# A change to a kernel

A Trainium2 kernel in raw Bass. Each change is traced through the code before it is run; then its result is given, and at the end why.

## The inputs

From the reference program:

~~~python
D_MODEL = 1024
BATCH = 1
SEQ = 512
DEPTH = 1
N_MEM = 256
GDN_HEADS = 8
GDN_DK = 128
GDN_DV = 128
GDN_KW = GDN_HEADS * GDN_DK
GDN_VW = GDN_HEADS * GDN_DV
SHORT_CONV = 4
CHUNK = 64
CONV_CH = D_MODEL
CONV_WIDTH = 31
XATTN_HEADS = 4
XATTN_HD = D_MODEL // XATTN_HEADS
D_FF = 2816
QKV_W = 2 * GDN_KW + GDN_VW
IN_SIZES = (QKV_W, GDN_VW, GDN_HEADS, GDN_HEADS, 2 * CONV_CH, 2 * D_MODEL)
IN_WIDTH = QKV_W + GDN_VW + 2 * GDN_HEADS + 2 * CONV_CH + 2 * D_MODEL
DN_ALPHA = (2 * DEPTH) ** 0.25
DN_BETA = (8 * DEPTH) ** -0.25
LN_EPS = 1e-5
RMS_EPS = 1e-6
_first_inputs = first_inputs
_narrow_inputs = first_inputs
HEAD_DIM = 64
RET_HEADS = 8
NSA_HEADS = 8
NSA_KV_HEADS = 2
NSA_GROUP = NSA_HEADS // NSA_KV_HEADS
D_RET = RET_HEADS * HEAD_DIM
D_NSA = NSA_HEADS * HEAD_DIM
D_MIX = D_RET + D_NSA
D_KV = NSA_KV_HEADS * HEAD_DIM
N_BRANCH = 3
RET_CHUNK = 128
ROPE_THETA = 10000.0
CMP_BLOCK = 32
CMP_STRIDE = 16
CMP_HIDDEN = 256
SLC_BLOCK = 64
SLC_TOPK = 16
EPS = 1e-6
def setup_inputs(seed=0):
    out = dict(first_inputs(seed))
    for name, value in second_inputs(seed + 1).items():
        if name != "x":
            out[name + "_2"] = value
    for name, value in third_inputs(seed + 2).items():
        if name != "x":
            out[name + "_3"] = value
    return out
def setup_inputs(seed=0):
    import zlib
    import numpy as np
    out = dict(_drawn_inputs(seed))
    spreads = {}
    factors = {'b_gate_3': 8.0}
    for name, (base, spread) in spreads.items():
        noise = np.random.default_rng([zlib.crc32(name.encode()), seed]).standard_normal(out[name].shape)
        drawn = base * np.exp(spread * noise) if base else spread * noise
        out[name] = __import__('jax').numpy.asarray(drawn.astype(out[name].dtype))
    for name, factor in factors.items():
        out[name] = (out[name] * factor).astype(out[name].dtype)
    return out
~~~

## The kernel

This version passes the check below. Parts that the changes do not touch are left out, as marked.

~~~python
import numpy as np
import concourse.bass as bass
from concourse import mybir
F32 = mybir.dt.float32
F32R = mybir.dt.float32r
ACT = mybir.ActivationFunctionType
ALU = mybir.AluOpType
AX = mybir.AxisListType
P = 128
T = 512
D = 1024
KC = D // P
NT = T // P
DFF = 2816
FC = DFF // P
N_MEM = 256
ALPHA = 2.0 ** 0.25
LN_EPS = 1e-5
RMS_EPS = 1e-6
# ... lines 20 to 22 left out
CHUNK = 64
# ... lines 24 to 27 left out
HD = 64
# ... lines 29 to 36 left out
MLA_QK = 96
# ... lines 38 to 70 left out
        self.sem, self.base, self.pending, self.times = sem, 0, 0, 1
    def at(self, n):
        return n + self.base
    def n(self, by=1, times=1):
        self.pending += by * times
        return by
# ... lines 77 to 80 left out
        at = (nc.sbuf_base + 63) // 64 * 64
# ... lines 82 to 90 left out
        self.pair = place("pair_scratch", [P, 2 * KC, T], F32, at)
        at += 2 * KC * T * 4
        self.A = place("arena", [P, 56, T], F32, at)
# ... lines 94 to 103 left out
        self.small = place("small", [P, 1184], F32, at)
        at += 1184 * 4
        assert at <= nc.sbuf_usable_end
        self.ps = nc.alloc_psum_tensor("psum", [P, 8, 512], F32)
    def s(self, name):
        if name not in self.signals:
            self.signals[name] = Signal(self.nc.alloc_semaphore(name))
        return self.signals[name]
    def eps(self, value):
        return self.vec("eps", {LN_EPS: 0, RMS_EPS: 1, 1.0: 2, 64 * RMS_EPS: 3}[value])
    def mat(self, name):
        return self.mats[:, MAT[name], :]
    def block_mask(self, name):
        at = BLOCKS.index(name)
# ... lines 118 to 129 left out
    pairs = (n - peeled - 2) // 2
    done = peeled
# ... lines 132 to 140 left out
def stream_load(K, sp, name, between=None):
# ... lines 142 to 159 left out
def stream_split_lo(K, pool, name, after=None, ahead=False):
# ... lines 161 to 174 left out
def stream_act(K, act, name, evac=None, unroll=False, first=None, ahead=False):
# ... lines 176 to 185 left out
def stream_dve(K, dve, name, evac, unroll=False):
    tile_loop(dve, name, lambda t, g, uses, slot, times: evac(t, g, slot, times), unroll)
def three_products(K, out, whi, wlo, xhi, xlo, start, stop):
    K.nc.tensor.matmul(out, whi, xhi, start=start, stop=False)
    K.nc.tensor.matmul(out, whi, xlo, start=False, stop=False)
    return K.nc.tensor.matmul(out, wlo, xhi, start=False, stop=stop)
def stream_pe(K, pe, name, n=T, t0=0, split=False, x=None, ready="x_split", mid=None, peeled=0):
    xhi, xlo = x or (K.xhi, K.xlo)
    free = [K.s("bank_free_0"), K.s("bank_free_1")]
    done = [K.s("first_done"), K.s("tile_done")]
# ... lines 196 to 254 left out
        self.K = K
# ... lines 256 to 258 left out
        K, s = self.K, self.K.s
# ... lines 260 to 267 left out
                act.wait_ge(s("x_back").sem, s("x_back").at(0))
# ... lines 269 to 271 left out
        K, s = self.K, self.K.s
# ... lines 273 to 278 left out
        split_chunks(self.K, dve, 0, own=2)
    def pe(self, pe):
        K, s = self.K, self.K.s
# ... lines 282 to 296 left out
    done, split = K.s("y_hi_done"), K.s("y_split")
# ... lines 298 to 302 left out
def split_chunks(K, dve, unit, n=KC, width=T, x=None, own=KC):
    s, other = K.s("x_hi_done"), K.s("x_hi_act")
    xhi, xlo = x or (K.xhi, K.xlo)
    units = unit if isinstance(unit, list) else [unit + c for c in range(n)]
# ... lines 307 to 319 left out
def cast_chunks(K, act, unit, own, width=T, x=None):
    s = K.s("x_hi_act")
    xhi, xlo = x or (K.xhi, K.xlo)
    units = unit if isinstance(unit, list) else [unit + c for c in range(KC)]
    for c in range(own, KC):
        K.nc.scalar.activation(xhi[:, c, :width], K.A[:, units[c], :width], ACT.Copy).then_inc(s.sem, s.n())
def phase_ffn_in(K, name, weight=0.5, norm=None):
# ... lines 327 to 336 left out
                sp.dma_start(K.small[:, 0:320], K.dram["small"]).then_inc(K.s("loaded").sem, 16)
# ... lines 338 to 382 left out
    whole = n - 4
# ... lines 384 to 440 left out
    def __init__(self, K, last, wait_chunk, squares, scratch, shift_bank, t0=0, alpha=ALPHA):
        self.K, self.last, self.wait_chunk, self.squares, self.t0, self.alpha = K, last, wait_chunk, squares, t0, alpha
# ... lines 443 to 459 left out
        K, s, v = self.K, self.K.s, self.K.nc.vector
# ... lines 461 to 480 left out
        K, s, v = self.K, self.K.s, self.K.nc.vector
# ... lines 482 to 492 left out
        K, s = self.K, self.K.s
# ... lines 494 to 498 left out
        K, s, mm = self.K, self.K.s, self.K.nc.tensor.matmul
# ... lines 500 to 524 left out
        K, s = self.K, self.K.s
# ... lines 526 to 546 left out
    slot, rows = g % 2, slice(8 * half, 8 * half + 8)
# ... lines 548 to 550 left out
    ins = K.nc.scalar.activation(K.whi[:, slot, rows, :], K.raw[:, slot, rows, :], ACT.Copy)
# ... lines 552 to 562 left out
    slot, rows = g % 2, slice(8 * half, 8 * half + 8)
    pool.wait_ge(K.s("hi_ready").sem, g + 1)
    ins = K.nc.gpsimd.tensor_tensor(K.wlo[:, slot, rows, :], K.raw[:, slot, rows, :], K.whi[:, slot, rows, :].bitcast(F32),
                                    ALU.subtract)
# ... lines 567 to 569 left out
    def __init__(self, K, g, b, split=True, hi="x_hi_done", done="x_split"):
        self.hi, self.done = hi, done
        self.K, self.g, self.b, self.split = K, g, b, split
    def act(self, act, chunks=range(KC)):
        K, s = self.K, self.K.s
# ... lines 575 to 581 left out
        K, s, v, early = self.K, self.K.s, self.K.nc.vector, ShiftNorm.EARLY
# ... lines 583 to 595 left out
        K, s = self.K, self.K.s
# ... lines 597 to 601 left out
class ConvNorm:
    MEAN, VAR, SHIFT, FACTOR = 4, 5, 6, 7
# ... lines 604 to 606 left out
        self.K = K
# ... lines 608 to 617 left out
        K, s, mm = self.K, self.K.s, self.K.nc.tensor.matmul
# ... lines 619 to 640 left out
        K, s = self.K, self.K.s
# ... lines 642 to 651 left out
        K, s = self.K, self.K.s
# ... lines 653 to 665 left out
        K, s = self.K, self.K.s
# ... lines 667 to 695 left out
        K, s = self.K, self.K.s
# ... lines 697 to 710 left out
        K, s, v = self.K, self.K.s, self.K.nc.vector
# ... lines 712 to 731 left out
def split_lows(K, pool, first_unit, also=None):
# ... lines 733 to 739 left out
    def __init__(self, K, src, g, b, func=ACT.Identity, split=True):
        self.K, self.src, self.g, self.b, self.func, self.split = K, src, g, b, func, split
    def act(self, act):
        K, s = self.K, self.K.s
# ... lines 744 to 754 left out
        K, s = self.K, self.K.s
# ... lines 756 to 761 left out
def phase_stream(K, label, names, pe=None, act=None, dve=None, load=None, load_next=None, pe_last=None, presplit=None, presplit_to=None, width=T,
                 norm=None, beside=None, shift=None, ahead=False, between=None):
# ... lines 764 to 886 left out
    done, kept, squared = s("long_done"), s("long_kept"), s("squared")
# ... lines 888 to 961 left out
        for _ in range(7 if t < 12 else 16):
# ... lines 963 to 979 left out
    gates = GdnGates(K)
# ... lines 981 to 985 left out
        self.K, self.by_token, self.a_in, self.b_in = K, K.ps[:, 6, 0:64], K.ps[:, 4, 0:32], K.ps[:, 4, 32:64]
    def f(self, at, n=32):
# ... lines 988 to 993 left out
        step = self.K.s("gates_dve")
# ... lines 995 to 997 left out
        K = self.K
        K.nc.vector.tensor_copy(self.f(AB, 64), self.by_token).then_inc(K.s("ab_copied").sem, K.s("ab_copied").n())
    def pe_start(self, pe):
        K, s = self.K, self.K.s
        pe.wait_ge(s("ab_copied").sem, s("ab_copied").at(0))
        values = self.f(AB, 64).rearrange("p (i x s) -> p s x i", x=GDN_HEADS, s=2)
        for side in range(2):
# ... lines 1005 to 1007 left out
                last = K.nc.tensor.matmul(out[:, r], K.mat("ident")[:, CHUNK * r:CHUNK * r + CHUNK], values[:, side],
                                          start=True, stop=True)
        last.then_inc(s("gates_turned").sem, s("gates_turned").n())
    def dve_first(self, dve):
        K, f, by_head, link, v = self.K, self.f, self.by_head, self.link, self.K.nc.vector
# ... lines 1013 to 1023 left out
        K, f, link, v = self.K, self.f, self.link, self.K.nc.vector
# ... lines 1025 to 1032 left out
        K, f, a = self.K, self.f, self.K.nc.scalar
        done, dve_done = K.s("gates_act"), K.s("gates_dve")
# ... lines 1035 to 1041 left out
        K, f, a = self.K, self.f, self.K.nc.scalar
        done, dve_done = K.s("gates_act"), K.s("gates_dve")
# ... lines 1044 to 1048 left out
        K = self.K
# ... lines 1050 to 1053 left out
def phase_head_norm(K, label, items, scratch, eps=RMS_EPS, after=None, store=False, source=None):
# ... lines 1055 to 1110 left out
    units = K.A[:, at + h - h % 2:at + h - h % 2 + 2, :]
# ... lines 1112 to 1115 left out
SIDES = [slice(0, CHUNK), slice(CHUNK, 2 * CHUNK)]
# ... lines 1117 to 1129 left out
    A, W = K.A, K.pair
# ... lines 1131 to 1149 left out
                nc.gpsimd.tensor_tensor(blocks_of(packed(K, UU, h)), over_blocks(K.block_mask("ident")), blocks_of(small_w(LEVEL, h)),
                                        ALU.subtract).then_inc(s("mat_u").sem, s("mat_u").n())
# ... lines 1152 to 1211 left out
            def products(h):
                if h >= 2:
                    pe.wait_ge(s("mat_mt").sem, s("mat_mt").at(h - 1))
                for n, at in ((2, KK), (3, QQ)):
                    for i in range(NT):
                        for side, rows in enumerate(SIDES):
                            t = half_tile(i, side)
                            last = nc.tensor.matmul(bank(h, n)[rows, piece(i)], A[:, KK + h, t], A[:, at + h, t], start=True, stop=True)
                last.then_inc(s("mat_prod").sem, s("mat_prod").n())
# ... lines 1221 to 1368 left out
def phase_gdn_scan(K):
# ... lines 1370 to 1390 left out
    TURNED = [0, 1, 4, 5, 6, 7]
# ... lines 1392 to 1654 left out
NMAX, SUMS, RSUM = 704, 708, 712
def phase_attention(K, label, heads, p_unit, pt_unit, load=None):
# ... lines 1657 to 1661 left out
    def br(y):
        h, b = groups[y]
        return heads[h]["branches"][b]
    def prob(x):
        return p_unit[0][:, p_unit[1] + x % 4, :]
    def turned(y, mt):
        return pt_unit[0][:, pt_unit[1] + 4 * (y % 2) + mt, :]
# ... lines 1669 to 1671 left out
    def out_bank(h, o):
        return 5 + (len(heads[h]["out"]) * h + o) % 3
    def col(at, x):
        return K.small[:, at + x % 4:at + x % 4 + 1]
    with nc.Block() as block:
# ... lines 1677 to 1681 left out
        def _(pe):
            def scores(x):
# ... lines 1684 to 1699 left out
            def product(y):
# ... lines 1701 to 1706 left out
                bl = blocks(y, NT - 1)
# ... lines 1708 to 1724 left out
        def _(dve):
            def before(x):
# ... lines 1727 to 1729 left out
                if br(y)["bias"]:
                    cols, bias = br(y)["bias"](i)
# ... lines 1732 to 1738 left out
            def after(x):
                y, i = items[x]
                w = br(y)["width"](i)
                step = s("att_dve")
                dve.wait_ge(s("att_exp").sem, s("att_exp").at(x + 1))
                nc.vector.reciprocal(col(RSUM, x), col(SUMS, x)).then_inc(step.sem, step.n())
                dve.wait_ge(step.sem, step.base + step.pending)
                if br(y)["gate"]:
                    nc.vector.tensor_tensor(col(RSUM, x), col(RSUM, x), br(y)["gate"](i), ALU.mult).then_inc(step.sem, step.n())
                    dve.wait_ge(step.sem, step.base + step.pending)
                if br(y)["mask"]:
                    last = nc.vector.scalar_tensor_tensor(prob(x)[:, :w], prob(x)[:, :w], col(RSUM, x), br(y)["mask"](i),
                                                          ALU.mult, ALU.mult)
                else:
                    last = nc.vector.tensor_scalar(prob(x)[:, :w], prob(x)[:, :w], col(RSUM, x), None, ALU.mult)
                last.then_inc(s("att_prob").sem, s("att_prob").n())
            def evacuate(y):
                h, b = groups[y]
                if b < len(heads[h]["branches"]) - 1:
                    return
                dve.wait_ge(s("att_pv").sem, s("att_pv").at(y + 1))
                for o, (rows, unit) in enumerate(heads[h]["out"]):
                    if "times" in heads[h]:
                        last = nc.vector.tensor_tensor(A[rows, unit, :], K.ps[rows, out_bank(h, o), :],
                                                       heads[h]["times"], ALU.mult)
                        continue
                    last = nc.vector.tensor_copy(A[rows, unit, :], K.ps[rows, out_bank(h, o), :])
                last.then_inc(s("att_out").sem, s("att_out").n())
# ... lines 1767 to 1781 left out
        def _(act):
            def exponential(x):
# ... lines 1784 to 1788 left out
                nc.scalar.activation(prob(x)[:, :w], K.ps[:, x % 3, :w], ACT.Exp, bias=col(NMAX, x),
                                     accum_out=col(SUMS, x)).then_inc(s("att_exp").sem, s("att_exp").n())
            def copy(x):
                y, i = items[x]
                bl = blocks(y, i)
                act.wait_ge(s("att_turned").sem, s("att_turned").at(x + 1))
                if i == 0 and y >= 2:
                    act.wait_ge(s("att_pv").sem, s("att_pv").at(y - 1))
                w = bl[-1][1]
                at = pt_unit[1] + 4 * (y % 2)
                nc.scalar.activation(pt_unit[0][:w, at:at + len(bl), P * i:P * i + P],
                                     K.ps[:w, 3 + x % 2, :P * len(bl)].rearrange("p (m c) -> p m c", c=P),
                                     ACT.Copy).then_inc(s("att_copied").sem, s("att_copied").n())
# ... lines 1802 to 1810 left out
PMAX, PSUMS, PRSUM = 728, 736, 744
class FillTiles:
    BANK = 7
    STEPS = 2
# ... lines 1815 to 1822 left out
    def load(self, sp):
# ... lines 1824 to 1828 left out
    def products(self, pe, x, part):
        K, s = self.K, self.K.s
        for piece, slot in enumerate(self.slots):
            if slot != (x, part):
                continue
            f, step = piece // self.STEPS, piece % self.STEPS
            g, j = self.first + f // 2, f % 2
            if step == 0:
                if j == 0:
                    pe.wait_ge(s("lo_ready").sem, g + 1)
                if f >= 1:
                    pe.wait_ge(s("fill_taken").sem, s("fill_taken").at(f))
            for k in range(KC // self.STEPS * step, KC // self.STEPS * (step + 1)):
                last = three_products(K, K.ps[:, self.BANK, :], K.whi[:, g % 2, 8 * j + k, :], K.wlo[:, g % 2, 8 * j + k, :],
                                      K.xhi[:, k, :], K.xlo[:, k, :], k == 0, k == KC - 1)
            if step == self.STEPS - 1:
                last.then_inc(s(("first_done", "tile_done")[j]).sem, 1)
# ... lines 1846 to 1857 left out
    def gate(self, dve, x):
        s = self.K.s
        for f in range(self.halves):
            if self.gate_half and self.gated_at[f] == x:
# ... lines 1862 to 1868 stand in the diff
    for c in range(len(pairs)):
        branches = range(len(pairs[c]["branches"]))
# ... lines 1871 to 1888 stand in the diff
        return K.small[:, at + 8 * (items[x][0] % 2):at + 8 * (items[x][0] % 2) + 8]
    def rows_of_eight(ap, x):
        return ap.rearrange("p (u n) -> p u n", n=br(x)["width"](0))
    def by_side(ap, x):
        return ap.rearrange("p s (i n) -> p s i n", i=NT)
    def scored(x):
        return K.ps[:, scores_bank(x):scores_bank(x) + 2, :wide(x) // 2]
    def weighted(x):
        return prob(x)[:, 0, :wide(x)].rearrange("p (s n) -> p s n", s=2)
    def width(x):
        return br(x)["width"](items[x][1])
# ... lines 1900 to 1902 left out
    def prob(x):
        at = p_unit[1] + 2 * (x % 3)
        return p_unit[0][:, at:at + 2, :]
    def turned(x):
        if is_whole(x):
            return A[:, whole_units[items[x][0] % 2]:whole_units[items[x][0] % 2] + 2, :]
        at = pt_unit[1][x % 2]
        return pt_unit[0][:, at:at + 2, :]
# ... lines 1911 to 1918 stand in the diff
        @block.sync
        def _(sp):
            if load:
                load(sp)
            if x_back:
                sp.dma_start(A[:, 0:8, :], K.dram["keep_x"]).then_inc(s("x_back").sem, s("x_back").n(16))
            if fill:
                fill.load(sp)
            if x_back:
                sp.wait_ge(s("x_back").sem, s("x_back").at(16))
# ... lines 1929 to 1933 left out
        def _(pe):
            def scores(x):
                if x >= 2:
                    pe.wait_ge(s("att_exp").sem, s("att_exp").at(x - 1))
# ... lines 1938 to 1945 left out
                w = width(x)
                for side in range(2):
                    q, k = br(x)["scores"](items[x][1], side)
# ... lines 1949 to 1955 stand in the diff
                    p = rows_of_eight(prob(x)[:, 0, :wide(x)], x)
                    for i in range(NT):
                        for side in range(2):
                            last = nc.tensor.transpose(K.ps[:p.shape[2], 4 + side, P * i:P * i + P], p[:, NT * side + i, :], K.mat("ident"))
                    last.then_inc(s("att_turned").sem, s("att_turned").n())
                    return
                for side in range(2):
                    for m, w in blocks(x):
                        last = nc.tensor.transpose(K.ps[:w, 4 + side, P * m:P * m + P], prob(x)[:, side, P * m:P * m + w],
# ... lines 1965 to 1989 stand in the diff
            if fill:
                fill.products(pe, -1, 2)
            for x in range(n):
                turn(x)
                if fill:
# ... lines 1995 to 2005 left out
        def _(dve):
            def before(x):
                i, b = items[x][1], scores_bank(x)
                dve.wait_ge(s("att_scores").sem, s("att_scores").at(x + 1))
                if is_whole(x):
                    step, out, peak = s("att_bias"), by_side(scored(x), x), eight(WMAX, x).rearrange("p (s i) -> p s i", s=2)
                    nc.vector.tensor_tensor(out, out, br(x)["bias"], ALU.add).then_inc(step.sem, step.n())
                    dve.wait_ge(step.sem, step.base + step.pending)
                    nc.vector.tensor_reduce(peak, out, AX.X, ALU.max, negate=True).then_inc(step.sem, step.n())
                    dve.wait_ge(step.sem, step.base + step.pending)
                    low = peak.unsqueeze(3).broadcast_to([P, 2, NT, br(x)["width"](0)])
                    nc.vector.tensor_tensor(out, out, low, ALU.add).then_inc(
                        s("att_max").sem, s("att_max").n())
                    return
                w = width(x)
                if br(x)["bias"]:
                    at, bias = br(x)["bias"](i)
                    out = K.ps[:, b:b + 2, at]
                    nc.vector.tensor_tensor(out, out, bias, ALU.add).then_inc(s("att_bias").sem, s("att_bias").n())
# ... lines 2025 to 2083 stand in the diff
                b = scores_bank(x)
                act.wait_ge(s("att_max").sem, s("att_max").at(x + 1))
                if x >= 3:
                    act.wait_ge(s("att_turned").sem, s("att_turned").at(x - 2))
                if is_whole(x):
                    nc.scalar.activation(weighted(x), scored(x), ACT.Exp).then_inc(
                        s("att_exp").sem, s("att_exp").n())
                    return
                w = width(x)
# ... lines 2093 to 2104 stand in the diff
                    return
                bl = blocks(x)
                w = bl[-1][1]
                nc.scalar.activation(turned(x)[:w, :, :P * len(bl)], K.ps[:w, 4:6, :P * len(bl)],
                                     ACT.Copy).then_inc(s("att_copied").sem, s("att_copied").n())
# ... lines 2110 to 2120 left out
def copy_evac(K, unit_of, scale=1.0, func=ACT.Copy, bias=None):
    def act(act, t, g, slot):
        for j in range(2):
            c = 2 * t + j
            unit, f, sc, b = unit_of(c)
            wait_bank(K, act, g, j)
            kw = {"bias": b} if b is not None else {}
            K.nc.scalar.activation(unit, K.ps[:, 2 * slot + j, :unit.shape[-1]], f, scale=sc, **kw).then_inc(*free_bank(K, j))
# ... lines 2129 to 2143 left out
GATE = 0
W2K, W2V = 384, 512
HID, KCMP, VCMP = 768, 1024, 1056
def phase_mla_norms(K):
    nc, s = K.nc, K.s
    sq = K.pair
    with nc.Block() as block:
# ... lines 2151 to 2155 left out
        def _(act):
            for c in range(3):
                nc.scalar.activation(sq[:, c, :], K.A[:, 20 + c, :], ACT.Square).then_inc(s("squared").sem, s("squared").n())
            for i in range(2):
                act.wait_ge(s("var_ready").sem, s("var_ready").at(i + 1))
                nc.scalar.activation(sq[:, 3 + i, :], K.ps[:, 4 + i, :], ACT.Abs_reciprocal_sqrt,
                                     bias=K.eps(RMS_EPS)).then_inc(s("rstd_ready").sem, s("rstd_ready").n())
# ... lines 2163 to 2178 left out
class HeadNorms:
    def __init__(self, K, items, sq, rstd, bank):
        self.K, self.items, self.sq, self.rstd, self.bank = K, items, sq, rstd, bank
    def act(self, act):
# ... lines 2183 to 2188 left out
        for i in range(n):
# ... lines 2190 to 2194 left out
            a.activation(self.rstd[:, i % 2, :], K.ps[:, self.bank + i % 2, :], ACT.Abs_reciprocal_sqrt,
                         bias=K.eps(self.items[i][3])).then_inc(s("norm_rstd").sem, s("norm_rstd").n())
# ... lines 2197 to 2209 left out
def phase_rope(K, label, chunks, matrix, cos, sin, scratch, load=None, rows=P, copies=None, norms=None):
# ... lines 2211 to 2297 left out
def phase_in_2(K):
# ... lines 2299 to 2311 left out
    def act(act, t, g, slot):
        for j in range(2):
            wait_bank(K, act, g, j)
            bank = K.ps[:, 2 * slot + j, :]
            scale = 1.0
            if t in (4, 5):
                out = A[:, 24 + 2 * j:26 + 2 * j, 256 * (t - 4):256 * (t - 4) + 256]
                bank = bank.rearrange("p (b n) -> p b n", n=256)
# ... lines 2320 to 2350 left out
def phase_compress(K):
# ... lines 2352 to 2365 left out
    with nc.Block() as block:
# ... lines 2367 to 2396 left out
        def _(act):
# ... lines 2398 to 2405 left out
            nc.scalar.activation(W[:, 3, 0:N_CMP], K.ps[:, 7, 0:N_CMP], ACT.Abs_reciprocal_sqrt,
                                 bias=K.eps(RMS_EPS)).then_inc(s("cmp_rstd").sem, s("cmp_rstd").n())
        @block.tensor
        def _(pe):
# ... lines 2410 to 2445 left out
            nc.tensor.matmul(K.ps[:, 7, 0:N_CMP], K.mat("mean64"), W[:, 2, 0:N_CMP], start=True, stop=True).then_inc(
# ... lines 2447 to 2450 left out
def phase_retention(K):
# ... lines 2452 to 2456 left out
    SIDES = [slice(0, HD), slice(HD, 2 * HD)]
    def scores_bank(x):
        return 2 * (x % 3)
    def weighted(x, side):
        return A[:, WEIGHTED[x % 3] + side, :]
    SQ, RSTD = A[:, 0:2, :], A[:, 2:4, :]
    with nc.Block() as block:
        @block.tensor
        def _(pe):
            def scores(x):
# ... lines 2467 to 2473 left out
            def norm_sum(c):
                pe.wait_ge(s("norm_sq").sem, s("norm_sq").at(c + 1))
                nc.tensor.matmul(K.ps[:, 6 + c % 2, :], K.mat("mean64"), SQ[:, c % 2, :], start=True, stop=True).then_inc(
# ... lines 2477 to 2512 left out
        def _(act):
            for c in range(HEADS // 2):
# ... lines 2515 to 2522 left out
                nc.scalar.activation(RSTD[:, c % 2, :], K.ps[:, 6 + c % 2, :], ACT.Abs_reciprocal_sqrt, bias=K.eps(RMS_EPS)).then_inc(
                    s("norm_rstd").sem, s("norm_rstd").n())
    K.end_block()
def block2(K):
# ... lines 2527 to 2534 left out
    phase_rope(K, "rope_2", list(range(16, 24)), "rope64", A[:, 46, :], A[:, 47, :], A[:, 28:32, :], tables,
               norms=HeadNorms(K, [(32 + c, "chunk_ones", K.vec("q_norm_2"), 64 * RMS_EPS) for c in range(4)] +
                               [(42, "mean64", K.vec("k_slc"), RMS_EPS), (43, "mean64", K.vec("k_win"), RMS_EPS)],
                               A[:, 0:2, :], A[:, 2:4, :], 2))
    phase_retention(K)
# ... lines 2540 to 2547 stand in the diff
        return masks[:, at:at + 32 * NT].rearrange("p (i n) -> p i n", n=32)[:, :, :N_CMP].unsqueeze(1).broadcast_to([P, 2, NT, N_CMP])
    def tile_gates(c):
        return K.small[:, GATE:GATE + 24 * NT].rearrange("p (i n) -> p n i", n=24)[:, c:c + 5:4, :]
    SIDES = [slice(0, HD), slice(HD, 2 * HD)]
    pairs = []
    for c in range(4):
        branches = [{
            "scores": lambda i, g, c=c: (A[SIDES[g], 32 + c, P * i:P * i + P], K.small[SIDES[g], KCMP:KCMP + N_CMP]),
            "width": lambda i: N_CMP, "gate": tile_gates(c), "whole": True, "bias": each_tile(0), "mask": each_tile(128),
            "v": lambda m, g: K.small[:N_CMP, VCMP + HD * g:VCMP + HD * g + HD],
        }]
# ... lines 2559 to 2570 stand in the diff
            act.wait_ge(s("fill_gated").sem, s("fill_gated").at(f - 1))
        nc.scalar.activation(A[:, 52 + f % 2, :], bank, ACT.Tanh, scale=0.5)
        return nc.scalar.activation(A[:, units[f], :], bank, ACT.Copy, scale=0.5)
    def make_silu(dve, f):
        z = A[:, units[f], :]
        nc.vector.scalar_tensor_tensor(z, A[:, 52 + f % 2, :], 1.0, z, ALU.add, ALU.mult).then_inc(
            s("fill_gated").sem, s("fill_gated").n())
        dve.wait_ge(s("fill_gated").sem, s("fill_gated").at(f + 1))
# ... lines 2579 to 2586 stand in the diff
    uq = W[:, 8:11, :].rearrange("p a b -> p (a b)").rearrange("p (k n) -> p k n", k=2)
    ukv = W[:, 11:13, :].rearrange("p a b -> p (a b)")
    with nc.Block() as block:
        @block.sync
        def _(sp):
            sp.dma_start(A[:, 52:54, :], K.dram["rope_3"]).then_inc(s("reloaded").sem, s("reloaded").n(16))
# ... lines 2593 to 2609 left out
        def _(pool):
            lo_ahead(K, pool, "branches_3")
        @block.scalar
        def _(act):
# ... lines 2614 to 2620 stand in the diff
    K.end_block()
def phase_branches_out(K):
    nc, s = K.nc, K.s
    A = K.A
    y = K.rounded[44], K.rounded[12]
    shift = ShiftNorm(K, FIRST_TILE["out_3"] + 3, lambda eng, c: eng.wait_ge(s(f"bank_free_{c % 2}").sem, s(f"bank_free_{c % 2}").at(c // 2 + 1)),
# ... lines 2627 to 2645 left out
    def dve(dve, t, g, slot):
        if t == 0:
            dve.wait_ge(s("x_split").sem, s("x_split").at(KC))
        if t >= 4:
            for j in range(2):
# ... lines 2651 to 2653 left out
                nc.vector.scalar_tensor_tensor(A[:, c, :], A[:, c, :], ALPHA, K.ps[:, 2 * slot + j, :], ALU.mult,
                                               ALU.add).then_inc(*free_bank(K, j))
                shift.dve_chunk(dve, c)
            return
        for m in range(4):
# ... lines 2659 to 2663 left out
            if t >= 2:
                dve.wait_ge(s("branch_taken").sem, s("branch_taken").at(4 * t + m + 1))
                nc.vector.tensor_tensor(A[:, c - 8, :], A[:, c - 8, :], A[:, c, :], ALU.add).then_inc(
                    s("y_ready").sem, s("y_ready").n())
                split_ready(K, dve, c - 32, c - 8, y, s("y_ready"), c - 31)
    def act(act, t, g, slot):
        if t >= 4:
# ... lines 2671 to 2677 stand in the diff
    A = K.A
    names = ["out_2", "qk_3", "v_3", "rest_3"]
    mixed = K.rounded[24], K.rounded[32]
# ... lines 2681 to 2685 left out
    def dve(dve, t, g, slot):
        if t >= 4:
            return
        for j in range(2):
            c = 2 * t + j
            wait_bank(K, dve, g, j)
            nc.vector.scalar_tensor_tensor(A[:, c, :], A[:, c, :], 1.0, K.ps[:, 2 * slot + j, :], ALU.mult,
                                           ALU.add).then_inc(*free_bank(K, j))
            split_ready(K, dve, c, c, (K.xhi, K.xlo), s(f"bank_free_{j}"), t + 1)
    def act(act, t, g, slot):
# ... lines 2696 to 2698 left out
        for j in range(2):
            wait_bank(K, act, g, j)
            bank = K.ps[:, 2 * slot + j, :]
            c = 2 * t + j
            if t in (4, 5):
                out = A[:, 16 + 2 * j:18 + 2 * j, 256 * (t - 4):256 * (t - 4) + 256]
                nc.scalar.activation(out, bank.rearrange("p (b n) -> p b n", n=256), ACT.Copy).then_inc(*free_bank(K, j))
            else:
                nc.scalar.activation(A[:, 8 + c, :], bank, ACT.Copy, scale=HD ** -0.5 if t < 2 else 1.0).then_inc(*free_bank(K, j))
# ... lines 2708 to 2713 left out
        sp.wait_ge(s("spilled").sem, s("spilled").at(16))
    phase_stream(K, "in_3", names, pe=pe, act=act, dve=dve, presplit=8, presplit_to=mixed, load=load_bias, load_next=spill_x)
    table = A[:, 40:54, :].rearrange("p a b -> p (a b)").rearrange("p (h j c) -> p h j c", h=HEADS, c=GRID_W)
# ... lines 2717 to 2747 stand in the diff
def program(nc, dram):
    K = Kernel(nc, dram)
    phase_start(K)
# ... lines 2751 to 2775 left out
def pairs(wa, wb):
# ... lines 2777 to 2854 left out
def kernel(**inputs):
# ... lines 2856 to 2885 left out
    small = np.concatenate([
# ... lines 2887 to 2920 left out
~~~

## The check

Each version is built for the chip and then run in the instruction-level simulator with its race detector on. The run must end, and the outputs must be finite and agree with the reference within bounds. A version can fail by a data race, a semaphore race, a deadlock, NaN or inf, wrong values, a read of memory that it has not written, or a refusal by the build. The simulator fills memory that was never written with NaN and refuses most reads of bytes that still belong to an earlier tile.

## Change 1, to the kernel above

~~~diff
--- before.py
+++ after.py
@@ -1862,7 +1862,7 @@
                 dve.wait_ge(s("fill_taken").sem, s("fill_taken").at(f + 1))
                 self.gate_half(dve, f)
 WMAX, WSUM, WRSUM = 768, 784, 800
-def phase_attention_pairs(K, label, pairs, p_unit, pt_unit, load=None, fill=None, x_back=False, whole_units=None):
+def phase_attention_pairs(K, label, pairs, p_unit, pt_unit, rows_out, load=None, fill=None, x_back=False, whole_units=None):
     nc, s = K.nc, K.s
     A = K.A
     items = []
@@ -1871,18 +1871,28 @@
         at_once = [b for b in branches if pairs[c]["branches"][b].get("whole")]
         items += [(c, None, b) for b in at_once] + [(c, i, b) for i in range(NT) for b in branches if b not in at_once]
     n = len(items)
-    ends = {}
+    units, unit_of, ends = [], [], {}
     for x, (c, i, b) in enumerate(items):
-        ends[c] = x
+        if not units or i is None or units[-1][0] != (c, i):
+            units.append(((c, i), []))
+        units[-1][1].append(x)
+        unit_of.append(len(units) - 1)
+        ends[c] = len(units) - 1
     SIDES = [slice(0, HD), slice(HD, 2 * HD)]
     def br(x):
         return pairs[items[x][0]]["branches"][items[x][2]]
     def is_whole(x):
         return items[x][1] is None
-    def first_of(x):
-        return items[x][1] == 0 and (x == 0 or items[x - 1][1] is None or items[x - 1][0] != items[x][0])
-    def products(x):
-        return sum(not is_whole(y) for y in range(x + 1))
+    def place_of(x):
+        return units[unit_of[x]][1].index(x)
+    def last_of(u):
+        return units[u][1][-1]
+    def ended_by(x):
+        return unit_of[x] if x >= 0 and last_of(unit_of[x]) == x else None
+    def wholes(x):
+        return sum(is_whole(y) for y in range(x + 1))
+    def scaled_units(u):
+        return sum(key[1] is not None for key, _ in units[:u + 1])
     def wide(x):
         return NT * 2 * br(x)["width"](0)
     def eight(at, x):
@@ -1911,8 +1921,11 @@
     def scores_bank(x):
         return 2 * (x % 2)
     OUTS = 1 if fill else 2
-    def out_bank(c):
-        return 6 + c % OUTS
+    def out_bank(u):
+        return 6 + u % OUTS
+    def of_unit(at, u):
+        wide = 2 * len(units[u][1])
+        return K.small[:, at + wide * (u % (8 // wide)):at + wide * (u % (8 // wide)) + wide]
     def cols(at, x):
         return K.small[:, at + 2 * (x % 4):at + 2 * (x % 4) + 2]
     with nc.Block() as block:
@@ -1949,7 +1962,10 @@
                     last = nc.tensor.matmul(K.ps[:, scores_bank(x) + side, :w], q, k[:, :w], start=True, stop=True)
                 last.then_inc(s("att_scores").sem, s("att_scores").n())
             def turn(x):
-                pe.wait_ge(s("att_prob").sem, s("att_prob").at(x + 1))
+                if is_whole(x):
+                    pe.wait_ge(s("att_prob").sem, s("att_prob").at(wholes(x)))
+                else:
+                    pe.wait_ge(s("att_exp").sem, s("att_exp").at(x + 1))
                 if x >= 1:
                     pe.wait_ge(s("att_copied").sem, s("att_copied").at(x))
                 if is_whole(x):
@@ -1965,25 +1981,28 @@
                                                    K.mat("ident"))
                 last.then_inc(s("att_turned").sem, s("att_turned").n())
             def product(x):
-                c, i, b = items[x]
+                u, place = unit_of[x], place_of(x)
+                bank = out_bank(u)
+                pe.wait_ge(s("att_copied").sem, s("att_copied").at(x + 1))
+                if place == 0 and u >= OUTS:
+                    pe.wait_ge(s("att_out").sem, s("att_out").at(u - OUTS + 1))
                 if is_whole(x):
+                    for side, rows in enumerate(SIDES):
+                        last = nc.tensor.matmul(K.ps[rows, bank, :], br(x)["v"](0, side), turned(x)[:br(x)["width"](0), side, :],
+                                                start=True, stop=True)
+                    last.then_inc(s("att_pv").sem, s("att_pv").n())
                     return
-                pe.wait_ge(s("att_copied").sem, s("att_copied").at(x + 1))
-                if c >= OUTS and first_of(x):
-                    pe.wait_ge(s("att_out").sem, s("att_out").at(c - OUTS + 1))
-                opens = b == min(range(len(pairs[c]["branches"])), key=lambda u: (bool(pairs[c]["branches"][u].get("whole")), u))
-                alone = not any(branch.get("whole") for branch in pairs[c]["branches"])
-                if opens and not alone:
-                    at, branch = whole_units[c % 2], [u for u in pairs[c]["branches"] if u.get("whole")][0]
-                    for side, rows in enumerate(SIDES):
-                        nc.tensor.matmul(K.ps[rows, out_bank(c), P * i:P * i + P], branch["v"](0, side),
-                                         A[:branch["width"](0), at + side, P * i:P * i + P], start=True, stop=False)
                 bl = blocks(x)
                 for m, w in bl:
                     for side, rows in enumerate(SIDES):
-                        last = nc.tensor.matmul(K.ps[rows, out_bank(c), P * i:P * i + P], br(x)["v"](m, side),
-                                                turned(x)[:w, side, P * m:P * m + P], start=alone and opens and m == 0,
-                                                stop=b == len(pairs[c]["branches"]) - 1 and m == bl[-1][0])
+                        last = nc.tensor.matmul(K.ps[rows, bank, P * place:P * place + P], br(x)["v"](m, side),
+                                                turned(x)[:w, side, P * m:P * m + P], start=m == 0, stop=m == bl[-1][0])
+                if x == last_of(u):
+                    pe.wait_ge(s("att_recip").sem, s("att_recip").at(scaled_units(u)))
+                    for y in range(place + 1):
+                        for side, rows in enumerate(SIDES):
+                            r = of_unit(PRSUM, u)[:, 2 * y + side:2 * y + side + 1].broadcast_to([P, HD])
+                            last = nc.tensor.matmul(K.ps[rows, bank, P * (2 + y):P * (3 + y)], r, K.mat("ident"), start=True, stop=True)
                 last.then_inc(s("att_pv").sem, s("att_pv").n())
             scores(0)
             scores(1)
@@ -2025,59 +2044,68 @@
                     dve.wait_ge(s("att_bias").sem, s("att_bias").base + s("att_bias").pending)
                 nc.vector.tensor_reduce(cols(PMAX, x), K.ps[:, b:b + 2, :w], AX.X, ALU.max, negate=True).then_inc(
                     s("att_max").sem, s("att_max").n())
-            def after(x):
-                i, step = items[x][1], s("att_dve")
+            step = s("att_dve")
+            def then(ins):
+                ins.then_inc(step.sem, step.n())
+                dve.wait_ge(step.sem, step.base + step.pending)
+            def scale_whole(x):
                 dve.wait_ge(s("att_exp").sem, s("att_exp").at(x + 1))
-                if is_whole(x):
-                    p, r, w = prob(x)[:, 0, :wide(x)], eight(WRSUM, x), br(x)["width"](0)
-                    def then(ins):
-                        ins.then_inc(step.sem, step.n())
-                        dve.wait_ge(step.sem, step.base + step.pending)
-                    then(nc.vector.tensor_reduce(eight(WSUM, x), rows_of_eight(p, x), AX.X, ALU.add))
-                    then(nc.vector.tensor_tensor(by_side(weighted(x), x), by_side(weighted(x), x), br(x)["mask"], ALU.mult))
-                    then(nc.vector.reciprocal(r, eight(WSUM, x)))
-                    pair = r.rearrange("p (s i) -> p s i", s=2)
-                    then(nc.vector.tensor_tensor(pair, pair, br(x)["gate"], ALU.mult))
-                    nc.vector.tensor_tensor(rows_of_eight(p, x), rows_of_eight(p, x), r.unsqueeze(2).broadcast_to([P, 2 * NT, w]),
-                                            ALU.mult).then_inc(s("att_prob").sem, s("att_prob").n())
-                    return
-                w = width(x)
-                nc.vector.reciprocal(cols(PRSUM, x), cols(PSUMS, x)).then_inc(step.sem, step.n())
-                dve.wait_ge(step.sem, step.base + step.pending)
-                if br(x)["gate"]:
-                    nc.vector.tensor_tensor(cols(PRSUM, x), cols(PRSUM, x), br(x)["gate"](i), ALU.mult).then_inc(step.sem, step.n())
-                    dve.wait_ge(step.sem, step.base + step.pending)
-                for side in range(2):
-                    p, r = prob(x)[:, side, :w], cols(PRSUM, x)[:, side:side + 1]
-                    if br(x)["mask"]:
-                        last = nc.vector.scalar_tensor_tensor(p, p, r, br(x)["mask"](i), ALU.mult, ALU.mult)
+                p, r, w = prob(x)[:, 0, :wide(x)], eight(WRSUM, x), br(x)["width"](0)
+                then(nc.vector.tensor_reduce(eight(WSUM, x), rows_of_eight(p, x), AX.X, ALU.add))
+                then(nc.vector.tensor_tensor(by_side(weighted(x), x), by_side(weighted(x), x), br(x)["mask"], ALU.mult))
+                then(nc.vector.reciprocal(r, eight(WSUM, x)))
+                pair = r.rearrange("p (s i) -> p s i", s=2)
+                then(nc.vector.tensor_tensor(pair, pair, br(x)["gate"], ALU.mult))
+                nc.vector.tensor_tensor(rows_of_eight(p, x), rows_of_eight(p, x), r.unsqueeze(2).broadcast_to([P, 2 * NT, w]),
+                                        ALU.mult).then_inc(s("att_prob").sem, s("att_prob").n())
+            def reciprocals(u):
+                (c, i), xs = units[u]
+                dve.wait_ge(s("att_exp").sem, s("att_exp").at(xs[-1] + 1))
+                r = of_unit(PRSUM, u)
+                last = nc.vector.reciprocal(r, of_unit(PSUMS, u))
+                if "gates" in pairs[c]:
+                    then(last)
+                    r = r.rearrange("p (b s) -> p b s", s=2)
+                    last = nc.vector.tensor_tensor(r, r, pairs[c]["gates"](i), ALU.mult)
+                last.then_inc(s("att_recip").sem, s("att_recip").n())
+            def evacuate(u):
+                (c, i), xs = units[u]
+                dve.wait_ge(s("att_pv").sem, s("att_pv").at(xs[-1] + 1))
+                bank, done = K.ps[:, out_bank(u), :], s("att_out")
+                if i is None:
+                    last = nc.vector.tensor_copy(A[:, pairs[c]["out"], :], bank)
+                else:
+                    out, w = A[:, pairs[c]["out"], P * i:P * i + P], P * len(xs)
+                    then(nc.vector.tensor_copy(rows_out[:, :w], bank[:, 2 * P:2 * P + w]))
+                    if len(xs) == 1:
+                        last = nc.vector.tensor_tensor(out, bank[:, 0:P], rows_out[:, :P], ALU.mult)
                     else:
-                        last = nc.vector.tensor_scalar(p, p, r, None, ALU.mult)
-                last.then_inc(s("att_prob").sem, s("att_prob").n())
-            def evacuate(c):
-                dve.wait_ge(s("att_pv").sem, s("att_pv").at(products(ends[c])))
-                out, bank = A[:, pairs[c]["out"], :], K.ps[:, out_bank(c), :]
-                if "times" in pairs[c]:
-                    last = nc.vector.tensor_tensor(out, bank, pairs[c]["times"], ALU.mult)
-                else:
-                    last = nc.vector.tensor_copy(out, bank)
-                last.then_inc(s("att_out").sem, s("att_out").n())
+                        then(nc.vector.tensor_tensor(bank[:, 0:w], bank[:, 0:w], rows_out[:, :w], ALU.mult))
+                        then(nc.vector.tensor_tensor(out, out, bank[:, 0:P], ALU.add))
+                        last = nc.vector.tensor_tensor(out, out, bank[:, P:2 * P], ALU.add)
+                last.then_inc(done.sem, done.n())
+                if u == ends[c] and "times" in pairs[c]:
+                    dve.wait_ge(done.sem, done.base + done.pending)
+                    out = A[:, pairs[c]["out"], :]
+                    nc.vector.tensor_tensor(out, out, pairs[c]["times"], ALU.mult)
             if load:
                 dve.wait_ge(s("reloaded").sem, s("reloaded").at(16))
             before(0)
             before(1)
-            after(0)
+            if is_whole(0):
+                scale_whole(0)
             for x in range(n):
-                if x + 1 < n:
-                    after(x + 1)
                 if x + 2 < n:
                     before(x + 2)
-                c = items[x][0] - 1
-                if c >= 0 and x == ends[c] + OUTS:
-                    evacuate(c)
+                if x + 1 < n and is_whole(x + 1):
+                    scale_whole(x + 1)
+                if ended_by(x) is not None and not is_whole(x):
+                    reciprocals(unit_of[x])
+                if ended_by(x - 1) is not None:
+                    evacuate(unit_of[x - 1])
                 if fill:
                     fill.gate(dve, x)
-            evacuate(len(pairs) - 1)
+            evacuate(unit_of[n - 1])
         @block.scalar
         def _(act):
             def exponential(x):
@@ -2093,12 +2121,12 @@
                 for side in range(2):
                     last = nc.scalar.activation(prob(x)[:, side, :w], K.ps[:, b + side, :w], ACT.Exp,
                                                 bias=cols(PMAX, x)[:, side:side + 1],
-                                                accum_out=cols(PSUMS, x)[:, side:side + 1])
+                                                accum_out=of_unit(PSUMS, unit_of[x])[:, 2 * place_of(x) + side:2 * place_of(x) + side + 1])
                 last.then_inc(s("att_exp").sem, s("att_exp").n())
             def copy(x):
                 act.wait_ge(s("att_turned").sem, s("att_turned").at(x + 1))
-                if x >= 2 and products(x - 2):
-                    act.wait_ge(s("att_pv").sem, s("att_pv").at(products(x - 2)))
+                if x >= 2:
+                    act.wait_ge(s("att_pv").sem, s("att_pv").at(x - 1))
                 if is_whole(x):
                     w = br(x)["width"](0)
                     nc.scalar.activation(turned(x)[:w], K.ps[:w, 4:6, :], ACT.Copy).then_inc(s("att_copied").sem, s("att_copied").n())
@@ -2540,8 +2568,8 @@
     masks = A[:, 46, :]
     def load(sp):
         sp.dma_start(masks[:, 0:384], K.dram["masks_2"]).then_inc(s("reloaded").sem, s("reloaded").n(16))
-    def gate(b, c):
-        return lambda i: K.small[:, GATE + 24 * i + 8 * b + c:GATE + 24 * i + 8 * b + c + 5:4]
+    def gates(c):
+        return lambda i: K.small[:, GATE + 24 * i + 8:GATE + 24 * i + 24].rearrange("p (b n) -> p b n", n=8)[:, :, c:c + 5:4]
     def both(ap):
         return ap.unsqueeze(1).broadcast_to([P, 2, ap.shape[1]])
     def each_tile(at):
@@ -2559,12 +2587,12 @@
         for b in (1, 2):
             branches.append({
                 "scores": lambda i, g, c=c, b=b: (A[SIDES[g], 32 + c, P * i:P * i + P], A[SIDES[g], 41 + b, :]),
-                "width": lambda i: P * (i + 1), "gate": gate(b, c), "mask": None,
+                "width": lambda i: P * (i + 1),
                 "bias": lambda i: (slice(P * i, P * i + P), both(masks[:, 256:384])),
                 "v": lambda m, g, b=b: A[:, 44 + m // 2, 256 * (m % 2) + P * (b - 1) + HD * g:
                                          256 * (m % 2) + P * (b - 1) + HD * g + HD],
             })
-        pairs.append({"out": 12 + c, "times": A[:, 36 + c, :], "branches": branches})
+        pairs.append({"out": 12 + c, "times": A[:, 36 + c, :], "branches": branches, "gates": gates(c)})
     units = [36, 37, 38, 39, 28, 29, 30, 31]
     def take_gate(act, f, bank):
         if f >= 2:
@@ -2579,8 +2607,9 @@
         if f >= 4:
             nc.vector.tensor_tensor(A[:, 4 + f, :], A[:, 4 + f, :], z, ALU.mult)
     slots = [((9 * p) // 4, 2) for p in range(16)]
-    phase_attention_pairs(K, "nsa", pairs, (A, 16), (A, [48, 50]), load,
+    phase_attention_pairs(K, "nsa", pairs, (A, 16), (A, [48, 50]), A[:, 54, :2 * P], load,
                           fill=FillTiles(K, "gates_2", slots, take_gate, make_silu), x_back=True, whole_units=[24, 26])
+MLA_Q = [12, 13, 14, 15, 40, 41, 42, 43]
 def phase_mla_in(K):
     nc, s = K.nc, K.s
     A, W = K.A, K.pair
@@ -2614,7 +2643,7 @@
             hi_ahead(K, act, "branches_3")
             for x in range(20):
                 act.wait_ge(s("mla_ready").sem, s("mla_ready").at(x + 1))
-                rows, unit = (MLA_QK, 8 + x) if x < 8 else (HD, 44 + x - 8) if x < 16 else (P, x)
+                rows, unit = (MLA_QK, MLA_Q[x]) if x < 8 else (HD, 44 + x - 8) if x < 16 else (P, x)
                 nc.scalar.activation(A[:rows, unit, :], K.ps[:rows, x % 4, :], ACT.Copy,
                                      scale=MLA_QK ** -0.5 if x < 8 else 1.0).then_inc(s("mla_taken").sem, s("mla_taken").n())
             act.wait_ge(s("reloaded").sem, s("reloaded").at(16))
@@ -2671,7 +2700,7 @@
             return
         for c in range(24 + 4 * t, 28 + 4 * t):
             nc.scalar.activation(A[:, c, :], A[:, c, :], ACT.Sigmoid).then_inc(s("gate_ready").sem, s("gate_ready").n())
-    phase_stream(K, "branches_out", ["branches_3", "out_3"], pe=pe, act=act, dve=dve, presplit=[40, 41, 42, 43, 8, 9, 10, 11],
+    phase_stream(K, "branches_out", ["branches_3", "out_3"], pe=pe, act=act, dve=dve, presplit=[8, 9, 10, 11] + MLA_Q[:4],
                  shift=shift, ahead="full")
 def block3(K):
     nc, s = K.nc, K.s
@@ -2717,31 +2746,31 @@
     SIDES = [slice(0, HD), slice(HD, 2 * HD)]
     pairs = []
     for c in range(HEADS // 2):
-        pairs.append({"out": 40 + c, "branches": [{
+        pairs.append({"out": 8 + c, "branches": [{
             "scores": lambda i, side, c=c: (A[SIDES[side], 8 + c, P * i:P * i + P], A[SIDES[side], 12 + c, :]),
-            "width": lambda i: T, "gate": None, "mask": None,
+            "width": lambda i: T,
             "bias": lambda i, c=c: (slice(0, T), table[:, 2 * c:2 * c + 2, 6 - 2 * i:14 - 2 * i, :].rearrange("p h j c -> p h (j c)")),
             "v": lambda m, side, c=c: A[:, 16 + m, HD * (2 * c + side):HD * (2 * c + side) + HD],
         }]})
     def take_gate(act, c, bank):
         return nc.scalar.activation(A[:, 24 + c, :], bank, ACT.Identity, bias=K.vec("b_gate_3", c))
     slots = [(-1, 2), (-1, 2)] + [(x, part) for x in range(15) for part in range(2)]
-    phase_attention_pairs(K, "na", pairs, (A, 0), (A, [6, 54]), fill=FillTiles(K, "gates_3", slots, take_gate))
+    phase_attention_pairs(K, "na", pairs, (A, 0), (A, [6, 54]), K.small[:, 1024:1152], fill=FillTiles(K, "gates_3", slots, take_gate))
     phase_mla_norms(K)
     phase_mla_in(K)
     def copies(act):
         for h in range(HEADS):
             nc.scalar.activation(A[HD:MLA_QK, 44 + h, :], A[HD:MLA_QK, 23, :], ACT.Copy)
-    phase_rope(K, "rope_3", [23] + list(range(8, 16)), "rope32", A[:MLA_QK, 52, :], A[:MLA_QK, 53, :], K.pair[:, 12:16, :], rows=MLA_QK,
+    phase_rope(K, "rope_3", [23] + MLA_Q, "rope32", A[:MLA_QK, 52, :], A[:MLA_QK, 53, :], K.pair[:, 12:16, :], rows=MLA_QK,
                copies=copies)
     pairs = []
     for c in range(HEADS // 2):
-        pairs.append({"out": 8 + c, "branches": [{
-            "scores": lambda i, side, c=c: (A[:MLA_QK, 8 + 2 * c + side, P * i:P * i + P], A[:MLA_QK, 44 + 2 * c + side, :]),
-            "width": lambda i: T, "gate": None, "mask": None, "bias": None,
+        pairs.append({"out": MLA_Q[c], "branches": [{
+            "scores": lambda i, side, c=c: (A[:MLA_QK, MLA_Q[2 * c + side], P * i:P * i + P], A[:MLA_QK, 44 + 2 * c + side, :]),
+            "width": lambda i: T, "bias": None,
             "v": lambda m, side, c=c: A[:, 16 + m, HD * (2 * c + side):HD * (2 * c + side) + HD],
         }]})
-    phase_attention_pairs(K, "mla", pairs, (K.pair, 0), (K.pair, [6, 8]), x_back=True)
+    phase_attention_pairs(K, "mla", pairs, (K.pair, 0), (K.pair, [6, 8]), K.small[:, 1024:1152], x_back=True)
     phase_branches_out(K)
     phase_ffn_in(K, "ffn3_in", 1.0, norm=ShiftedAffine(K, "ln1_g_3", "ln1_b_3"))
     phase_ffn_out(K, "ffn3_out")
~~~

### Trace

1. Hunks in order.
   - Signature gains `rows_out`.
   - Items are grouped into `units`; `ends`, `unit_of`, `place_of`, `ended_by`, `wholes` and `scaled_units` follow.
   - `out_bank(u)` rotates by unit. `of_unit` picks columns of `PSUMS` (736..743) and `PRSUM` (744..751) in `K.small`.
   - `turn` waits on `att_prob` for wholes and on `att_exp` otherwise.
   - `product` gives each item its own accumulation group, adds matmuls of the broadcast reciprocal, and waits on `att_recip`.
   - DVE: `scale_whole`, `reciprocals(u)`, `evacuate(u)` and a new loop order.
   - ACT: `accum_out` goes to `of_unit(PSUMS, ...)`; `copy` waits `att_pv` at `x - 1`.
   - Callers: `gates(c)`, `A[:, 54, :2 * P]`, `K.small[:, 1024:1152]`, `MLA_Q`, na output in 8..11, mla output in 12..15, new `presplit` list.

2. Unit numbering for nsa. Each pair has a whole branch 0 and tiled branches 1 and 2, so nine items. Pair 0: x=0 is the whole, u=0; x=1,2 give u=1; x=3,4 give u=2; x=5,6 give u=3; x=7,8 give u=4. Pair 1: x=9 is the whole, u=5; x=10,11 give u=6. In total n=36 items and 20 units. For na and mla there is one branch, so u equals x and n=16.

3. Bank 6 in nsa (`OUTS = 1`). A tiled unit writes columns 0..127 and 128..255, then the reciprocal rows at 256..511. Does the second item's `start=m == 0` spoil the first? `start` clears bits over the bank and not data, per the Trainium skill's PSUM page, and the first item's group has already ended. The reciprocal matmuls likewise open after both groups close. Values survive.

4. Operands. `r` is `[P, 1].broadcast_to([P, HD])` as stationary with `ident` moving: output [64, 128] equals r of each token along the columns, on rows of each side. In `evacuate`, `bank * rows_out` has one PSUM input and one SBUF input, and with two items per unit the output is fp32 in PSUM; both adds take SBUF plus one PSUM input. These forms respect the one-PSUM-input limit. `rows_out` holds 256 columns for nsa and 128 for the others, which matches `w`.

5. Gates. `GATE + 24 * i + 8` to `+ 24` splits as (b=2, n=8), and `c:c + 5:4` picks c and c+4; with c=3 that is 3 and 7, inside eight. The result [P, 2, 2] matches `r` as (b s). Closed.

6. Bank reuse. `product` at place 0 of u waits `att_out` at u. `evacuate(u - 1)` runs in DVE trip x, where x is the first item of u, and increments `att_out` once per unit. For u=1, x=1 waits for 1, given by `evacuate(0)` in trip 1. The counts agree. The order of `scores(x + 2)` and `product(x)` in the PE loop is left out, so the trip relation rests on the unseen lines.

7. `att_recip`: `scaled_units(4)` = 4 and `reciprocals(4)` is the fourth increment. For u=6 it is 5. Counts agree. `att_prob` counts only wholes, and `wholes(9)` = 2 matches the second `scale_whole`.

8. Column slots for sums. With two items per tiled unit, `wide` is 4 and there are `8 // 4` = 2 slots: `at + 4 * (u % 2)`. Units 1, 2, 3, 4 use slots 1, 0, 1, 0. Is a slot read before the next writer? Unit 3 starts at x=5. `exponential(5)` waits `att_max` at 6, which `before(5)` raises in DVE trip 3, after `reciprocals(1)` in trip 2. DVE is in order and `reciprocals` ends before that: with gates, `then(last)` waits for the reciprocal itself. So 1 to 3 is ordered, and 2 to 4 by the same arithmetic: `before(7)` in trip 5, `reciprocals(2)` in trip 4.

9. Now across the whole item, which uses up a unit number without using a slot. Unit 4 has slot 0, unit 5 is the whole, and unit 6 has 6 % 2 = 0: slot 0 again, `K.small[:, 736:740]`. The writer is `exponential(10)`, with `accum_out=of_unit(PSUMS, 6)` at columns 736 and 737. The reader is `nc.vector.reciprocal(r, of_unit(PSUMS, 4))` in DVE trip 8. What orders write after read?
   - DVE trip 8 in text order: `before(10)`, then `scale_whole(9)`, then `reciprocals(4)`. So `att_max` reaches 11 before the read is even issued.
   - `exponential(10)` waits `att_max` at 11 and `att_turned` at 8. `turn(7)` needs only `att_exp` 8 and `att_copied` 7.

10. Does a PE or ACT neighbour close it? The placement of `exponential` among the `copy` calls is left out. If it follows `copy(8)`, that waits `att_turned` 9, where `turn(8)` needs `att_exp` 9, and `att_pv` 7, i.e. `product(6)`, which needs `att_recip` of unit 3. If it follows even `copy(9)`, that adds `att_pv` 8, `product(7)`, which is not the last of unit 4 and has no recip wait, and `att_turned` 10, needing `att_prob` 2 from `scale_whole(9)`, still before `reciprocals(4)`. The first instruction tied to `reciprocals(4)` is `product(8)`, whose `att_pv` 9 is awaited by `copy(10)`. `copy(10)` cannot precede `exponential(10)`: it needs `turn(10)`, which waits `att_exp` at 11. So no wait orders the accumulator write after the reciprocal read.

11. Likelihood on the clock: `scale_whole(9)` is five DVE instructions, each awaited except the last, between `before(10)` and the read. ACT has that span to run `exponential(10)`. If it lands first, unit 4's first branch is normalised by sums of pair 1. The same pattern recurs at units 9 and 11 (both slot 1) and at 14 and 16.

12. PRSUM for units 4 and 6: `reciprocals(6)` is in trip 11, after `evacuate(4)` in trip 9 waited `att_pv` 9, so PE's read is over. No fault there.

13. na: q at `8 + c` and output at `8 + c`, tile i. `evacuate` of (c, i) waits `att_pv`, later on PE than `scores` of that tile; later tiles use other columns. Four slots of two columns rotate with u = x, and `before(x + 4)` comes well after `reciprocals(x)`. Ordered.

14. mla: outputs 12..15 against q units 12,13 / 14,15 / 40,41 / 42,43. Output 13 is written in pair 1, after pair 0's scores; output 14 in pair 2, after pair 1's. `presplit` [8..11, 12..15] keeps the na-then-mla order. `K.rounded[12]` is written in branches_out only for t >= 2, after `x_split` at `KC`. No clash seen.

15. Weighing: counts, bank use and operand forms hold, and no cycle appears in the printed waits. The fault is the two-slot rotation indexed by `u`, which skips a parity at each whole unit. An unordered WAR between ACT's `accum_out` and DVE's `reciprocal` on `K.small` 736..737 follows at x=10, and the race detector should report it before output values are compared.

Verdict before the run: it fails with a data race (chance of passing: 6 in 100).

### Result

The version failed with a data race.

~~~text
RaceCondition: Single-core race (core 0)
READ(small_67) without proper synchronization with prior op WRITE(small_67) which is Activation instruction #798, but this READ is only synchronized with Activation instructions through #796.
Prior Instruction I-13403 : ACT Activation wait:S[att_turned]>=24 out=[dt.float32@arena_55_set+9216:[[28672, 128], [1, 128]], dt.float32@small_67_set+736:[[1184, 128], [1, 1]]] in=[dt.float32@psum_set:[[4096, 128], [1, 128]], dt.float32@small_67_set+732:[[1184, 128], [1, 1]], 1, 0] func=ActivationFunctionType.Exp 
Current Instruction I-13012 : DVE Reciprocal wait:S[att_exp]>=25 out=[dt.float32@small_67_set+744:[[1184, 128], [1, 4]]] in=[dt.float32@small_67_set+736:[[1184, 128], [1, 4]]]  update:S[att_dve]++1
~~~

## Trying a fix

Step 9 found it: Activation #798 is the first half of `exponential(10)`, with bias at 732 and sum at 736; the DVE Reciprocal reading 736 to 739 is `reciprocals(4)`. Slots must rotate by tiled units, so `of_unit` needs `scaled_units(u)`. `out_bank(u)` serves every unit and stays.

~~~diff
--- before.py
+++ after.py
@@ -1926,5 +1926,6 @@
     def of_unit(at, u):
         wide = 2 * len(units[u][1])
-        return K.small[:, at + wide * (u % (8 // wide)):at + wide * (u % (8 // wide)) + wide]
+        first = at + wide * (scaled_units(u) % (8 // wide))
+        return K.small[:, first:first + wide]
     def cols(at, x):
         return K.small[:, at + 2 * (x % 4):at + 2 * (x % 4) + 2]
~~~

Unit 6 now takes slot 1, last read by `reciprocals(3)` in trip 6, before `before(10)` in trip 8 lets `exponential(10)` start. Unit 7 takes slot 0; `before(12)` in trip 10 follows `reciprocals(4)`. `PRSUM` moves alike, and `evacuate` has waited for the older product. No column or count is added. The remaining risk is a second fault that this early stop hid, in `evacuate`, `rows_out` or the unit moves. Chance of passing: 80 in 100.

The patched version failed with a data race.

~~~text
RaceCondition: Single-core race (core 0)
WRITE(small_67) without proper synchronization with prior op READ(small_67) which is DVE instruction #1392, but this WRITE is only synchronized with DVE instructions through #1391.
Prior Instruction I-16518 : DVE TensorTensor wait:S[att_dve]>=113 out=[dt.float32@arena_55_set+6144:[[28672, 128], [1, 128]]] in=[dt.float32@psum_set+3072:[[4096, 128], [1, 128]], dt.float32@small_67_set+1024:[[1184, 128], [1, 128]]] op=AluOpType.mult  update:S[att_out]++1
Current Instruction I-16524 : DVE TensorCopy wait:S[att_pv]>=58 out=[dt.float32@small_67_set+1024:[[1184, 128], [1, 128]]] in=[dt.float32@psum_set+3840:[[4096, 128], [1, 128]]]  update:S[att_dve]++1
~~~

### A second try, on top of the first

The first fault is gone: the run passes the nsa items, and another fault shows that the earlier stop hid. DVE #1392, in mla's unit 0, multiplies bank 6 (offset 3072) by `rows_out` at 1024 into unit 12. The current `TensorCopy` of unit 1, from bank 7 (3840 = 3584 + 256), overwrites 1024 and knows DVE only through #1391. With one item per unit that multiply is `last`, which raises `att_out` unawaited. In na, `OUTS` is 1: `product(u + 1)` waits for it, so `att_pv` carries the order. In mla, `OUTS` is 2 and `product(u + 1)` waits only for unit `u - 1`. The change's shared `rows_out` set this off. `evacuate` must await its own `att_out`; columns 1152 to 1183 are too few for a second buffer.

~~~diff
--- before.py
+++ after.py
@@ -2086,6 +2086,6 @@
                         last = nc.vector.tensor_tensor(out, out, bank[:, P:2 * P], ALU.add)
                 last.then_inc(done.sem, done.n())
+                dve.wait_ge(done.sem, done.base + done.pending)
                 if u == ends[c] and "times" in pairs[c]:
-                    dve.wait_ge(done.sem, done.base + done.pending)
                     out = A[:, pairs[c]["out"], :]
                     nc.vector.tensor_tensor(out, out, pairs[c]["times"], ALU.mult)
~~~

DVE now waits in every `evacuate` for its own last increment, so the multiply's read of `rows_out` is complete before the next copy. The wait needs no other engine, so it adds no cycle, and no count changes; `times` keeps its wait. In mla, sums and reciprocals rotate over four slots behind `att_pv`. What remains is a later fault in mla's unit moves or the new `presplit` order, which no run has reached. Chance of passing: 83 in 100.

The patched version passed the check.

The run confirms both patches together; the patched version was not run on a chip. Moving the wait out of the `if` cures the mla fault. It also waits where nsa's `then` and na's `att_pv` already ordered `rows_out`. A wait just before the copy into `rows_out` would spare whole units. "`product(u + 1)` waits only for unit `u - 1`" is false at u = 0: `u >= OUTS` fails, so it waits for no unit.

## Why change 1 failed

The rule that decides the first fault, that engines are ordered only by semaphores, comes from the Trainium skill's architecture page. Before the change, `cols(PSUMS, x)` rotated by item, and `after(x)` ran three trips before `before(x + 4)`, so the read lay ahead of the signal that released the next writer.

A chip is exposed too: unit 4 could be normalised by a sum of pair 1 (not run).

The second fault rests on a rule of the check: a write over bytes that the same engine still reads counts as ordered only when a wait, direct or through another engine, or an explicit drain covers that read. Program order on DVE alone was not accepted. The runs do not show whether a chip would meet this second fault. Before the change there was no `rows_out`: `evacuate` went from PSUM to `A` in one instruction.

The trace in hindsight. Step 9 decided the first fault. Step 10 tried two positions for the left-out placement of `exponential`, but its case behind `copy(9)` leaves out program order on PE: if `turn(9)` is issued after `product(8)`, `att_turned` at 10 comes after `reciprocals(4)`, and an `exponential(10)` behind `copy(9)` would be ordered. The lines that place these calls are left out; the reported race shows that no such order held. Step 6 rested on the unseen PE loop order, and its wait for `att_out` at u holds only where `OUTS` is 1: in mla, where it is 2, the wait is at u - 1, and the first two units have none. The repeats at units 9 and 11 and at 14 and 16 in step 11 follow from the same arithmetic and have not been run separately; the patched version has none of them.

The trace missed the second fault. Step 4 checked the width of `rows_out` but not its reuse from one unit to the next, and steps 13 to 15 looked at units, slots, counts and banks without asking what releases that buffer when `OUTS` is 2.

To carry over. When a rotating buffer's index changes from items to groups, check that every group number counted really uses a slot, and trace the first reuse across each group that does not. Compare the signal that releases the next writer with the place of the last read in the reader's program order. Do the same for a new single scratch buffer, once for each caller, since a wait that covers it with one output bank may not do so with two.
